# A change to a kernel

A Trainium2 kernel in raw Bass. Each change is traced through the code before it is run; then its result is given, and at the end why.

## The inputs

From the reference program:

~~~python
D_MODEL = 1024
BATCH = 1
SEQ = 256
DEPTH = 1
HEAD_DIM = 64
A_HEADS = 8
B_HEADS = 8
N_SELF_HEADS = A_HEADS + B_HEADS
W_A = A_HEADS * HEAD_DIM
W_B = B_HEADS * HEAD_DIM
MOBA_BLOCK = 256
MOBA_TOPK = 3
MOBA_Q_CHUNK = 64
Q_BLOCK = 128
DSA_KV_RANK = 256
IDX_HEADS = 8
IDX_DIM = 32
DSA_TOPK = 256
REL_BUCKETS = 32
REL_MAX_DIST = 128
X_HEADS = 4
W_X = X_HEADS * HEAD_DIM
MEM_LEN = 256
N_GROUPS = 4
EXPERTS_PER_GROUP = 8
N_EXPERTS = N_GROUPS * EXPERTS_PER_GROUP
EXPERT_TOPK = 2
D_EXPERT = 512
MOE_BLOCK = 256
EPS = 1e-6
NEG = -1e30
OFF_AQ = 0
OFF_AK = OFF_AQ + W_A
OFF_AV = OFF_AK + W_A
OFF_BQ = OFF_AV + W_A
OFF_CKV = OFF_BQ + W_B
OFF_IQ = OFF_CKV + DSA_KV_RANK
OFF_IK = OFF_IQ + IDX_HEADS * IDX_DIM
OFF_IW = OFF_IK + IDX_DIM
OFF_GA = OFF_IW + IDX_HEADS
OFF_GB = OFF_GA + D_MODEL
IN_COLS = OFF_GB + D_MODEL
kernel_name = 'hybrid_moba_dsa_hmoe_block'
_drawn_inputs = setup_inputs
def setup_inputs(seed: int = 0) -> dict:
    key = jax.random.key(seed)
    ks = jax.random.split(key, 26)
    def nrm(k, shape, scale):
        return jax.random.normal(k, shape, jnp.float32) * scale
    def gain(k, shape):
        return 1.0 + 0.02 * jax.random.normal(k, shape, jnp.float32)
    L = DEPTH
    return {
        'x': nrm(ks[0], (BATCH, SEQ, D_MODEL), 1.0),
        'mem': nrm(ks[1], (BATCH, MEM_LEN, D_MODEL), 1.0),
        'rel_bias': nrm(ks[2], (REL_BUCKETS, N_SELF_HEADS), 0.5),
        'final_norm': gain(ks[3], (D_MODEL,)),
        'norm_mix': gain(ks[4], (L, D_MODEL)),
        'w_in': nrm(ks[5], (L, D_MODEL, IN_COLS), D_MODEL ** -0.5),
        'ckv_norm': gain(ks[6], (L, DSA_KV_RANK)),
        'w_uk': nrm(ks[7], (L, DSA_KV_RANK, W_B), DSA_KV_RANK ** -0.5),
        'w_uv': nrm(ks[8], (L, DSA_KV_RANK, W_B), DSA_KV_RANK ** -0.5),
        'w_oa': nrm(ks[9], (L, W_A, D_MODEL), W_A ** -0.5),
        'w_ob': nrm(ks[10], (L, W_B, D_MODEL), W_B ** -0.5),
        'w_out': nrm(ks[11], (L, D_MODEL, D_MODEL), D_MODEL ** -0.5),
        'norm_x': gain(ks[12], (L, D_MODEL)),
        'mem_norm': gain(ks[13], (L, D_MODEL)),
        'wq_x': nrm(ks[14], (L, D_MODEL, W_X), D_MODEL ** -0.5),
        'wk_x': nrm(ks[15], (L, D_MODEL, W_X), D_MODEL ** -0.5),
        'wv_x': nrm(ks[16], (L, D_MODEL, W_X), D_MODEL ** -0.5),
        'wo_x': nrm(ks[17], (L, W_X, D_MODEL), W_X ** -0.5),
        'norm_moe': gain(ks[18], (L, D_MODEL)),
        'w_group': nrm(ks[19], (L, D_MODEL, N_GROUPS), D_MODEL ** -0.5),
        'b_group': nrm(ks[20], (L, N_GROUPS), 0.01),
        'w_router': nrm(ks[21], (L, D_MODEL, N_EXPERTS), D_MODEL ** -0.5),
        'b_router': nrm(ks[22], (L, N_EXPERTS), 0.01),
        'w1': nrm(ks[23], (L, N_EXPERTS, D_MODEL, D_EXPERT), D_MODEL ** -0.5),
        'w3': nrm(ks[24], (L, N_EXPERTS, D_MODEL, D_EXPERT), D_MODEL ** -0.5),
        'w2': nrm(ks[25], (L, N_EXPERTS, D_EXPERT, D_MODEL), D_EXPERT ** -0.5),
    }
def setup_inputs(seed=0):
    import zlib
    import numpy as np
    out = dict(_drawn_inputs(seed))
    spreads = {}
    factors = {'final_norm': 9.034,
     'ckv_norm': 4.828,
     'norm_x': 4.887,
     'mem_norm': 4.769,
     'b_group': 33.496,
     'b_router': 43.473,
     'norm_moe': 8.0}
    for name, (base, spread) in spreads.items():
        noise = np.random.default_rng([zlib.crc32(name.encode()), seed]).standard_normal(out[name].shape)
        drawn = base * np.exp(spread * noise) if base else spread * noise
        out[name] = jnp.asarray(drawn.astype(out[name].dtype))
    for name, factor in factors.items():
        out[name] = (out[name] * factor).astype(out[name].dtype)
    return out
~~~

## The kernel

This version passes the check below. Parts that the changes do not touch are left out, as marked.

~~~python
import math
from contextlib import ExitStack
import numpy as np
import concourse.bass as bass
from concourse import mybir
ALU = mybir.AluOpType
ACT = mybir.ActivationFunctionType
AX_X = mybir.AxisListType.X
F32 = mybir.dt.float32
F32R = mybir.dt.float32r
I32 = mybir.dt.int32
BF16 = mybir.dt.bfloat16
P = 128
T, D = 256, 1024
TT = T // P
# ... lines 16 to 44 left out
RING = 3
# ... lines 46 to 52 left out
SLOT = 4096
SLICE = SLOT // SHARE
# ... lines 55 to 65 left out
def shape_constants():
# ... lines 67 to 78 left out
    for m, n in enumerate(dist):
# ... lines 80 to 86 left out
JOBS = (["iq", "ikw", "ckv", "aq0", "aq1", "ckvT", "ak0", "ak1", "av0", "av1"]
        + [f"ga{i}" for i in range(4)]
        + ["bq0", "bq1", "kb0", "kb1", "vb0", "vb1", "gb0", "gb1", "oa0", "oa1", "gb2", "oa2", "gb3", "oa3"]
# ... lines 90 to 92 left out
CHUNKS = ["ckv_iq", "aq", "ak", "av", "ga0", "ga1", "bq", "uk_uv", "gb0", "gb1",
          "oa", "ob", "kx_qx", "out0", "out1", "vx_ox"]
CHUNK_SLOT = [c % RING for c in range(len(CHUNKS) - 1)] + [6]
LAST_JOB = {"ckv_iq": "ckv", "aq": "aq1", "ak": "ak1", "av": "av1", "ga0": "ga1", "ga1": "ga3",
            "uk_uv": "vb1", "bq": "bq1", "gb0": "gb1", "gb1": "gb3", "oa": "oa3", "ob": "ob3", "out0": "out1",
            "out1": "out3", "kx_qx": "qx", "vx_ox": "xo3"}
PARTS = {"uk_uv": 2, "out0": 2, "out1": 2, "kx_qx": 2, "vx_ox": 2}
assert CHUNK_SLOT[-1] == MOE_SLOTS[-2]
SPLITS = (["iq", "ikw", "ckv", "aq0", "aq1", "ak0", "ak1", "av0", "av1"] + [f"ga{i}" for i in range(4)]
          + ["bq0", "bq1", "gb0", "gb1", "oa0", "oa1", "gb2", "oa2", "gb3", "oa3"]
          + [f"ob{i}" for i in range(4)] + ["km"] + [f"out{i}" for i in range(4)] + ["qx", "vm"])
assert SPLITS.index("qx") % 2 == EARLY_HALF[8] and SPLITS[-1] == "vm"
STEP_JOBS = [("av0", "av1"), ("ga0", "ga1"), ("ga2", "ga3"), ("bq0", "bq1"), (None, "gb0"), ("gb1", "oa0"),
             ("oa1", "gb2"), ("oa2", "gb3"), ("oa3", None)]
POOL_LOW = ()
IKW = 3 * IDX_DIM + IDX_HEADS
def low_parts(name):
    by_pool = name in POOL_LOW
    return by_pool, sum((n in POOL_LOW) == by_pool for n in SPLITS[:SPLITS.index(name) + 1])
def landed(name):
    c = CHUNKS.index(name)
    s = CHUNK_SLOT[c]
    return s, 16 * sum(PARTS.get(CHUNKS[i], 1) for i in range(c + 1) if CHUNK_SLOT[i] == s)
def front_parts(s):
    return sum(PARTS.get(name, 1) for name, slot in zip(CHUNKS, CHUNK_SLOT) if slot == s)
def ring_place(q):
    return q - 1 if q > EXTRA_UNIT else q
def unit_landed(q):
    i = ring_place(q)
    s = MOE_SLOTS[i % MOE_RING]
    return s, 16 * (front_parts(s) + i // MOE_RING + 1)
def again_landed(j):
    i = (ALL_UNITS - 1 - AGAIN_RING + j % AGAIN_RING) % MOE_RING
    s = MOE_SLOTS[i]
    first_time = len(range(i, ALL_UNITS - 1, MOE_RING))
    return s, 16 * (front_parts(s) + first_time + j // AGAIN_RING + 1)
def decoder_layer(nc, x, mem, rel_bias, final_norm, norm_mix, w_in, ckv_norm, w_uk, w_uv, w_oa, w_ob,
                  w_out, norm_x, mem_norm, wq_x, wk_x, wv_x, wo_x, norm_moe, w_group, b_group,
                  w_router, b_router, w1, w3, w2, consts, buckets, below, out):
    with ExitStack() as ctx:
        def sb(name, shape, dt=F32):
# ... lines 134 to 139 stand in the diff
                return early.enter_context(nc.sbuf_tensor(name, shape, F32R))
            o_parts = sb_early("o_parts", [P, 4, 4, T])
            w_high = sb_early("w_high", [P, 2, 2048])
            w_low = sb_early("w_low", [P, 2, 2048])
        oA, oB = (o_parts[:, 0], o_parts[:, 1]), (o_parts[:, 2], o_parts[:, 3])
        tT_high, tT_low = (o_parts[:, i:i + 2].rearrange("p a b t -> p (a b) t") for i in (0, 2))
        slots_late = sb("slots_late", [P, 3, SLOT])
        attn_data = sb("attn_data", [P, 2, SLOT])
        x_sb = sb("x_sb", [P, TT, D])
        xn = sb("xn", [P, TT, D])
        with ExitStack() as early:
            h_high, h_low = (early.enter_context(nc.sbuf_tensor(f"h_{p}", [P, KD, T], F32R)) for p in ("high", "low"))
        slot_last = sb("slot_last", [P, SLOT])
# ... lines 153 to 158 stand in the diff
        ga = slot_mixed[:, 0:2048].rearrange("p (a b) -> p a b", a=KD)
        probT = slot_mixed[:, 2048:3584].rearrange("p (i h c) -> p i h c", i=2, h=2)
        ckvn = slot_mixed[:, 3584:4096].rearrange("p (t r) -> p t r", t=TT)
        slot_extra = sb("slot_extra", [P, SLOT])
        gb = slot_extra[:, 0:2048].rearrange("p (a b) -> p a b", a=KD)
        bias = attn_data[:, 0, :].rearrange("p (h c) -> p h c", h=2 * HEADS)
        aqT, akT = (attn_data[:, 1, i * 1024:(i + 1) * 1024].rearrange("p (a b) -> p a b", a=4) for i in range(2))
# ... lines 166 to 171 stand in the diff
        exact = sb("exact", [P, 4 * P], BF16)
        iw = sb("iw", [P, TT, IDX_HEADS])
        memory_kv_data = sb("memory_kv_data", [P, D])
        kbT = memory_kv_data[:].rearrange("p (a b) -> p a b", a=4)
        kmT = memory_kv_data[:, 0:512].rearrange("p (a b) -> p a b", a=2)
        vm = memory_kv_data[:, 512:1024].rearrange("p (a b) -> p a b", a=2)
        score = sb("score", [P, 3 * P])
        logit = xn[:].rearrange("p a b -> p (a b)")[:, 0:12 * P].rearrange("p (i h c) -> p i h c", i=2, h=2)
        const = sb("const", [P, K_KEPT])
        w_ikw = bqT.rearrange("p a b -> p (a b)")[:, 0:KD * (IDX_DIM + IDX_HEADS)].rearrange("p (k n) -> p k n", k=KD)
        w_rt = sb("w_rt", [P, KD, RT_ROWS])
        b_rt = sb("b_rt", [P, GROUPS + EXPERTS])
        gain = sb("gain", [P, 5, KD])
        qscale = sb("qscale", [P, TT])
        gain_c = sb("gain_c", [P, 2])
        rel_sb = sb("rel_sb", [BUCKETS, 2 * HEADS])
        half = sb("half", [P, 2])
        ssq = sb("ssq", [P, 6, 2])
        var = sb("var", [P, 6, 2])
        ssq_left = sb("ssq_left", [P, 1, 2])
        var_left = sb("var_left", [P, 2])
        rstd = sb("rstd", [P, 6, 2])
        top8 = sb("top8", [P, 2, 8])
        nmax = sb("nmax", [P, 8, 4])
        esum = sb("esum", [P, 8, 4])
        erec = sb("erec", [P, 8, 4])
        xnmax = sb("xnmax", [P, X_HEADS, 2])
        xsum = sb("xsum", [P, X_HEADS, 2])
        xrec = sb("xrec", [P, X_HEADS, 2])
        rs = sb("rs", [P, 4, TT])
        rl = sb("rl", [P, TT, GROUPS + EXPERTS])
        wanted = sb("wanted", [P, TT, 2, 8])
# ... lines 204 to 217 left out
        ckvT = iqT
# ... lines 219 to 232 left out
        actT = flat(vb)[:, 0:D_E].rearrange("p (f s) -> p f s", f=FC)
        selwT = flat(vb)[:, D_E:D_E + T]
# ... lines 235 to 239 left out
        ps = ctx.enter_context(nc.psum_tensor("ps", [P, 8, 512], F32))
# ... lines 241 to 274 left out
        s_done, s_read, max_set, exp_set, prob_set = (
            sem("s_done"), sem("s_read"), sem("max_set"), sem("exp_set"), sem("prob_set"))
        probT_done, probT_copied_a, probT_copied_v = (
            sem("probT_done"), sem("probT_copied_a"), sem("probT_copied_v"))
        o_done, o_copied = sem("o_done"), sem("o_copied")
        gates_set = sem("gates_set")
        merged_set = sem("merged_set")
        resid_set = sem("resid_set")
        xs_done, xmax_set, xexp_set, xprob_set = (
            sem("xs_done"), sem("xmax_set"), sem("xexp_set"), sem("xprob_set"))
        xpT_done, xpT_copied_a, xpT_copied_v = sem("xpT_done"), sem("xpT_copied_a"), sem("xpT_copied_v")
        xresid_set = sem("xresid_set")
        router_set, xturned, xT_copied = sem("router_set"), sem("xturned"), sem("xT_copied")
        rows_done, rows_copied = sem("rows_done"), sem("rows_copied")
        logits_done, rank_done, count_done, count_read, qscale_set = (
            sem("logits_done"), sem("rank_done"), sem("count_done"), sem("count_read"), sem("qscale_set"))
        rexp_asked, rexp_set = sem("rexp_asked"), sem("rexp_set")
        routed, most_set = sem("routed"), sem("most_set")
        sel_set, xe_done, xe_copied, selwT_done, selwT_copied = (
            sem("sel_set"), sem("xe_done"), sem("xe_copied"), sem("selwT_done"), sem("selwT_copied"))
        silu_set, act_set, actT_done, actT_copied = (
            sem("silu_set"), sem("act_set"), sem("actT_done"), sem("actT_copied"))
        y_left_done, y_copied_a, y_copied_v, added = (
            sem("y_left_done"), sem("y_copied_a"), sem("y_copied_v"), sem("added"))
        summed, again_done, fsq, frstd_set, out_written = (
            sem("summed"), sem("again_done"), sem("fsq"), sem("frstd_set"), sem("out_written"))
        left_weighted, left_set = sem("left_weighted"), sem("left_set")
        var_left_set, last_half_in = sem("var_left_set"), sem("last_half_in")
        out_set = [sem(f"out_set{t}") for t in range(TT)]
        dve_step, pool_step = sem("dve_step"), sem("pool_step")
        sel_made, moved = sem("sel_made"), sem("moved")
# ... lines 306 to 311 stand in the diff
            j = JOBS.index(name)
            return j % 2, j // 2 + 1
        def job_computed(eng, name):
            b, n = job(name)
            eng.wait_ge(proj_done[b], n)
            return ps[:, b, :]
        def job_evacuated(eng, name):
            b, n = job(name)
            eng.wait_ge(proj_free[b], n)
        def evacuates(ins, name):
            ins.then_inc(proj_free[job(name)[0]], 1)
        def chunk(name):
            return ring[CHUNK_SLOT[CHUNKS.index(name)]]
        def w512(name):
            return chunk(name).rearrange("p (k n) -> p k n", k=KD)
        def halves(name):
            return chunk(name).rearrange("p (a k n) -> p a k n", a=2, k=KD)
        def weights(name):
            if name in ("iq", "ckv"):
                return "ckv_iq", halves("ckv_iq")[:, ("iq", "ckv").index(name)]
            if name in ("km", "qx"):
                return "kx_qx", halves("kx_qx")[:, ("km", "qx").index(name)]
            if name == "vm":
                return "vx_ox", halves("vx_ox")[:, 0]
            stem, i = name[:-1], int(name[-1])
            if stem in ("oa", "ob"):
                return stem, chunk(stem).rearrange("p (k n) -> p k n", k=4)[:, :, 256 * i:256 * i + 256]
            if stem == "out":
                return f"out{i // 2}", halves(f"out{i // 2}")[:, i % 2]
            c = f"{stem}{i // 2}" if stem in ("ga", "gb") else stem
            return c, w512(c)[:, :, 256 * (i % 2):256 * (i % 2) + 256]
        def part(buf, name):
            k, n = (KD, IKW) if name == "ikw" else weights(name)[1].shape[1:]
            return buf[:, SPLITS.index(name) % 2, 0:k * n].rearrange("p (k n) -> p k n", k=k)
# ... lines 346 to 352 left out
        def chunk_landed(eng, name):
            s, v = landed(name)
            eng.wait_ge(slot_in[s], v)
        def weights_landed(eng, name):
            if name == "ikw":
                eng.wait_ge(ikw_in, 16)
            else:
                chunk_landed(eng, weights(name)[0])
# ... lines 361 to 365 left out
        def low_weights(eng, name):
            eng.wait_ge(split_high, SPLITS.index(name) + 1)
            for (src, low), (_, high) in zip(pieces(name, w_low), pieces(name, w_high)):
                m = eng.tensor_tensor(low, src, high.bitcast(F32), ALU.subtract)
            m.then_inc(low_set[low_parts(name)[0]], 1)
        w_in2, w_out2 = w_in[0], w_out[0]
        block = ctx.enter_context(nc.Block())
        @block.sync
        def _(sp):
            def cols(c0, n):
                return w_in2.rearrange("(k p) n -> p k n", p=P)[:, :, c0:c0 + n]
            def chunk_done(name):
                if name in SPLITS:
                    weights_split(sp, SPLITS[SPLITS.index(name) - 1])
# ... lines 380 to 382 left out
            def fill(name, parts, at=0):
                c = CHUNKS.index(name)
                s = CHUNK_SLOT[c]
                if s < RING and c >= RING:
                    chunk_done(LAST_JOB[CHUNKS[c - RING]])
                for src in parts:
                    n = src.shape[1] * src.shape[2]
                    dst = chunk(name)[:, at:at + n].rearrange("p (k n) -> p k n", n=src.shape[2])
# ... lines 391 to 405 left out
            for i, g in enumerate((mem_norm, norm_x, norm_moe)):
# ... lines 407 to 424 left out
            fill("uk_uv", [w[0].rearrange("(p k) n -> p k n", k=2) for w in (w_uk, w_uv)])
# ... lines 426 to 446 left out
            def load(q):
                step, j = q // MOE_CHUNKS, q % MOE_CHUNKS
                s = MOE_SLOTS[ring_place(q) % MOE_RING]
                if q == 0:
                    for i, signal in enumerate((first_unit_in, slot_in[s])):
                        load_slice(0, 0, i, SLICE // 2, ring[s][:, i * SLOT // 2:(i + 1) * SLOT // 2], signal)
# ... lines 453 to 468 left out
            def load_half(q, half, signal):
                s = MOE_SLOTS[ring_place(q)]
                at = slice(half * SLOT // 2, (half + 1) * SLOT // 2)
                src = expert_weights[2][:, q - 8:q - 7, at]
                sp.dma_start(ring[s][:, at].unsqueeze(1), src).then_inc(signal, 16)
            def load_pair(q, half, signal):
                matrix, i = q % 2, q // 2
                at = slice(half * SLOT // 2, (half + 1) * SLOT // 2)
                src = expert_weights[matrix][:, 2 * half:2 * half + 2, i * SLICE:(i + 1) * SLICE]
                sp.dma_start(ring[MOE_SLOTS[ring_place(q)]][:, at].rearrange("p (e n) -> p e n", e=2), src).then_inc(signal, 16)
            def load_early_pair(q):
                assert CHUNK_SLOT[CHUNKS.index(weights(EARLY_PAIR[q])[0])] == MOE_SLOTS[ring_place(q)]
# ... lines 481 to 492 left out
            assert MOE_SLOTS[0] == 7
            for i in range(1, MOE_RING):
# ... lines 495 to 501 left out
                if s < RING or s == 6:
                    chunk_done(LAST_JOB[[c for c, slot in zip(CHUNKS, CHUNK_SLOT) if slot == s][-1]])
# ... lines 504 to 521 left out
                elif s == 3:
                    weights_split(sp, "vm")
                    for early in (10, 8, 9):
                        load_half(early, EARLY_HALF[early], early_half_in[early])
            for q in range(MOE_RING + 1, ALL_UNITS):
                i = ring_place(q) - MOE_RING
                if i == 0:
                    sp.wait_ge(first_half_used, 1)
                    s = MOE_SLOTS[0]
                    sp.dma_start(ring[s][:, 0:SLOT // 2].unsqueeze(1),
                                 expert_weights[0][:, SHARE:SHARE + 1, 0:SLOT // 2]).then_inc(refill_in, 16)
                    sp.wait_ge(chunk_used, 1)
                    sp.dma_start(ring[s][:, SLOT // 2:].unsqueeze(1),
                                 expert_weights[0][:, SHARE:SHARE + 1, SLOT // 2:]).then_inc(slot_in[s], 16)
# ... lines 536 to 563 left out
        def _(pe):
# ... lines 565 to 587 left out
            def begin(name):
                b, n = job(name)
                if n > 1:
                    pe.wait_ge(proj_free[b], n - 1)
                return ps[:, b, :]
            def end(ins, name):
                ins.then_inc(proj_done[job(name)[0]], 1)
            def columns(name, w, src, blocks, width):
                o = begin(name)
                kk = w.shape[1]
                for i, c in enumerate(blocks):
                    for k in range(kk):
                        m = pe.matmul(o[:, i * width:(i + 1) * width], w[:, k, c * P:(c + 1) * P], src[:, k, :],
                                      start=(k == 0), stop=(k == kk - 1))
                end(m, name)
                return m
            def rows(name, w, src, tiles, c0, n):
                o = begin(name)
                kk = w.shape[1]
                for i, t in enumerate(tiles):
                    for k in range(kk):
                        m = pe.matmul(o[:, i * n:(i + 1) * n], src[:, k, t * P:(t + 1) * P], w[:, k, c0:c0 + n],
                                      start=(k == 0), stop=(k == kk - 1))
                end(m, name)
                return m
            def split_columns(name, src, ready=None):
                o = begin(name)
                wh, wl = part(w_high, name), part(w_low, name)
                kk = wh.shape[1]
                for low in range(2):
                    if low:
                        weights_split(pe, name)
                    else:
                        pe.wait_ge(split_high, SPLITS.index(name) + 1)
                    for i in range(2):
                        c = slice(i * P, i * P + P)
                        for k in range(kk):
                            if ready and i + low == 0:
                                ready(k)
                            for x_ in (src[:1] if low else src):
                                m = pe.matmul(o[:, i * T:(i + 1) * T], (wl if low else wh)[:, k, c], x_[:, k, :],
                                              start=(i + k + low == 0 and x_ is src[0]), stop=(low == 1 and k == kk - 1),
                                              skip_group_check=True)
                end(m, name)
            def split_rows(name, src, ready=None, between=None, inside=None):
                o = begin(name)
                wh, wl = part(w_high, name), part(w_low, name)
                for low in range(2):
# ... lines 636 to 639 left out
                    else:
                        pe.wait_ge(split_high, SPLITS.index(name) + 1)
                    for t in range(TT):
                        for k in range(KD):
# ... lines 644 to 647 left out
                            for x_ in (src[:1] if low else src):
                                m = pe.matmul(o[:, t * 256:(t + 1) * 256], x_[:, k, t * P:(t + 1) * P],
                                              (wl if low else wh)[:, k, :],
                                              start=(t + k + low == 0 and x_ is src[0]), stop=(low == 1 and k == KD - 1),
                                              skip_group_check=True)
                end(m, name)
# ... lines 654 to 668 left out
            o = begin("iq")
            wh, wl = part(w_high, "iq"), part(w_low, "iq")
            for j, (w, x_) in enumerate(((wh, h_high), (wl, h_high), (wh, h_low))):
                for k in range(KD):
# ... lines 673 to 686 left out
                    for i in range(2):
                        m = pe.matmul(o[:, i * T:(i + 1) * T], w[:, k, i * P:i * P + P], x_[:, k, :],
                                      start=(i + k + j == 0), stop=(k == KD - 1 and j == 2), skip_group_check=True)
            end(m, "iq")
            o = begin("ikw")
            pe.wait_ge(split_high, SPLITS.index("ikw") + 1)
            wh, wl = part(w_high, "ikw"), part(w_low, "ikw")
            for j, (w, x_) in enumerate(((wh, h_high), (wh, h_low), (wl, h_high))):
                if j == 2:
                    weights_split(pe, "ikw")
                for k in range(KD):
                    m = pe.matmul(o[0:IKW, 0:T], w[:, k, :], x_[:, k, :], start=(k + j == 0),
                                  stop=(k == KD - 1 and j == 2))
            end(m, "ikw")
            def index_logits(b):
                for rows_of, keys in ((slice(0, P), slice(0, P)), (slice(P, T), slice(0, T))):
                    for h in range(4):
                        q = slice(32 * h, 32 * h + 32)
                        to = slice(rows_of.start, rows_of.start + keys.stop)
                        m = pe.matmul(ps[:, 2 + h, to], iqT[q, b, rows_of], ikT[q, keys], start=True, stop=True)
                m.then_inc(idx_done, 1)
            def first_keys():
                job_evacuated(pe, "iq")
# ... lines 710 to 724 left out
            job_evacuated(pe, "ckv")
            o = begin("ckvT")
# ... lines 727 to 730 left out
            end(m, "ckvT")
            split_columns("ak0", h)
            split_columns("ak1", h)
            def scores(n):
                if n == 0:
                    for name in ("aq0", "aq1", "ak0", "ak1"):
                        job_evacuated(pe, name)
                if n == 4:
                    for name in ("bq0", "bq1", "kb0", "kb1"):
                        job_evacuated(pe, name)
# ... lines 741 to 743 left out
                for rows_of, keys in ((slice(0, P), slice(0, P)), (slice(P, T), slice(0, T))):
                    for h in range(2):
                        r, b = slice(HD * h, HD * h + HD), 2 + 2 * (n % 2) + h
                        to = slice(rows_of.start, rows_of.start + keys.stop)
                        m = pe.matmul(ps[:, b, to], q[r, n % 4, rows_of], k[r, n % 4, keys], start=True, stop=True)
                m.then_inc(s_done, 1)
            def turn_probs(n):
                pe.wait_ge(prob_set, n + 1)
                if n >= 1:
                    pe.wait_ge(o_split, n)
                for h in range(2):
                    if n >= 1:
                        pe.wait_ge((probT_copied_a, probT_copied_v)[h], n)
                    for c in range(3):
                        m = pe.transpose(ps[:, 6 + h, c * P:(c + 1) * P], logit[:, n % 2, h, c * P:(c + 1) * P], ident)
                    m.then_inc(probT_done, 1)
            def weigh(n):
                if n == 0:
                    job_evacuated(pe, "av0")
                    job_evacuated(pe, "av1")
                if n == 4:
                    job_evacuated(pe, "vb0")
                    job_evacuated(pe, "vb1")
                pe.wait_ge(probT_copied_a, n + 1)
                pe.wait_ge(probT_copied_v, n + 1)
                v = av if n < 4 else vb
                c0 = (n % 4) * P
                for t, s, c in ((0, 0, 0), (1, 0, 1), (1, 1, 2)):
                    for h in range(2):
                        r = slice(HD * h, HD * h + HD)
                        m = pe.matmul(ps[r, 6 + t, 3 * P:4 * P], v[:, s, c0 + HD * h:c0 + HD * h + HD],
                                      probT[:, n % 2, h, c * P:(c + 1) * P], start=(s == 0), stop=(s == t),
# ... lines 776 to 788 stand in the diff
                if name == "oa0":
                    pe.wait_ge(o_split, 4)
                split_columns(name, oA if name[:2] == "oa" else h)
            def first_of_b():
                o = begin("ob0")
                pe.wait_ge(split_high, SPLITS.index("ob0") + 1)
                wh, wl = part(w_high, "ob0"), part(w_low, "ob0")
                def products(ks, w, srcs, last=False):
                    for i in range(2):
                        for k in ks:
                            for src in srcs:
                                m = pe.matmul(o[:, i * T:(i + 1) * T], w[:, k, i * P:i * P + P], src[:, k, :],
                                              start=(i + k == 0 and w is wh and src is oB[0]),
                                              stop=(last and k == 3), skip_group_check=True)
                    return m
                products(range(3), wh, oB)
                weigh(7)
                weights_split(pe, "ob0")
                products(range(3), wl, oB[:1])
                pe.wait_ge(o_split, 8)
                products((3,), wh, oB)
                end(products((3,), wl, oB[:1], last=True), "ob0")
            pe.wait_ge(h_low_set, 8)
            split_rows("av0", h)
            scores(0)
            split_rows("av1", h)
            for n in range(1, 9):
                if n == 4:
                    latent()
                ahead, between = STEP_JOBS[n]
                gate_or_a(ahead)
                turn_probs(n - 1)
# ... lines 821 to 837 left out
            def query_products(c, o, ks, low=False):
                for k in ks:
                    if not low and c == 0:
                        h_ready(2)(k)
                    for x_ in ((tT_high,) if low else (tT_high, tT_low)):
                        m = pe.matmul(o[:, 0:T], (qx_low if low else qx_high)[:, k, c * P:c * P + P], x_[:, k, :],
                                      start=(k == 0 and not low and x_ is tT_high), stop=(low and k == KD - 1),
                                      skip_group_check=True)
                return m
            q0 = begin("qx0")
            pe.wait_ge(split_high, SPLITS.index("qx") + 1)
# ... lines 849 to 852 left out
            q1 = begin("qx1")
# ... lines 854 to 859 left out
            end(query_products(0, q0, range(6, KD), low=True), "qx0")
            query_products(1, q1, range(6, KD))
            end(query_products(1, q1, range(6, KD), low=True), "qx1")
            wo = chunk("vx_ox")[:, 2048:4096].rearrange("p (k n) -> p k n", k=2)
            job_evacuated(pe, "km")
            for c in range(2):
                job_evacuated(pe, f"qx{c}")
# ... lines 867 to 885 left out
            job_evacuated(pe, "vm")
            for c in range(2):
                o = begin(f"ox{c}")
# ... lines 889 to 894 left out
                end(m, f"ox{c}")
            chunk_landed(pe, "vx_ox")
# ... lines 897 to 915 left out
            o = begin("xo0")
            for k in range(2):
                job_evacuated(pe, f"ox{k}")
                m = pe.matmul(o, oxT[:, k, 0:P], wo[:, k, 0:512], start=(k == 0), stop=(k == 1))
            end(m, "xo0")
            rows("xo1", wo, oxT, (0,), 512, 512)
# ... lines 922 to 924 left out
            rows("xo2", wo, oxT, (1,), 0, 512)
            turn_for_router(1)
            rows("xo3", wo, oxT, (1,), 512, 512)
# ... lines 928 to 935 left out
            job_evacuated(pe, "xo3")
            job_evacuated(pe, "xo2")
# ... lines 938 to 957 left out
            def expert_step(it, unit, slices_in=False, slices_out=False):
# ... lines 959 to 976 left out
                def gather_first(i):
# ... lines 978 to 980 left out
                    for at, k in enumerate(ks):
# ... lines 982 to 1109 left out
        def _(act):
            def square(src, n, t, junk, signal):
                return act.activation(junk, src, ACT.Square, accum_out=ssq[:, n, t:t + 1]).then_inc(signal, 1)
            def scaled(src, n, t):
                return act.activation(xn[:, t, :].rearrange("p (k q) -> p k q", k=KD),
                                      src.rearrange("p (q k) -> p k q", k=KD), ACT.Copy, scale=rstd[:, n, t:t + 1])
            def split_turned(n, b, g, high):
                act.wait_ge(turn_done, 4 * n + b + 1)
                for k in range(2 * b, 2 * b + 2):
                    m = act.activation(high[:, k, :], turned[:, k, :], ACT.Copy, scale=gain[:, g, k:k + 1])
                m.then_inc(h_high_set, 1)
            def split_weights(u):
# ... lines 1122 to 1125 left out
                for src, dst in pieces(name, w_high):
                    m = act.activation(dst, src, ACT.Copy)
                m.then_inc(split_high, 1)
            def after(name):
                u = SPLITS.index(name) + 2
                if u < len(SPLITS):
                    split_weights(u)
            def copy_job(name, dst, src=None):
                o = job_computed(act, name)
                evacuates(act.activation(dst, o if src is None else src(o), ACT.Copy), name)
# ... lines 1136 to 1138 left out
            for i, signal in enumerate((iq_first_high, split_high)):
                act.wait_ge(iq_in[i], 16)
                act.activation(by_depths(part(w_high, "iq"), i), by_depths(weights("iq")[1], i), ACT.Copy).then_inc(signal, 1)
# ... lines 1142 to 1148 left out
            act.activation(ikT[2 * IDX_DIM:3 * IDX_DIM, :], o[2 * IDX_DIM:3 * IDX_DIM, 0:T], ACT.Copy)
            act.activation(ikT[3 * IDX_DIM:, :], o[2 * IDX_DIM:3 * IDX_DIM, 0:T], ACT.Copy).then_inc(keys_set, 1)
# ... lines 1151 to 1165 left out
            act.activation(mem_sb[:, 0, :], mem_sb[:, 0, :], ACT.Copy, scale=rstd[:, 1, 0:1]).then_inc(mem_scaled[0], 1)
# ... lines 1167 to 1170 left out
            for t in range(TT):
                m = act.activation(ckvn[:, t, :].rearrange("p (k q) -> p k q", k=2),
                                   o[:, t * RANK:(t + 1) * RANK].rearrange("p (q k) -> p k q", k=2),
                                   ACT.Copy, scale=rstd[:, 4, t:t + 1])
# ... lines 1175 to 1179 left out
            for name, buf in (("aq", aqT), ("ak", akT)):
# ... lines 1181 to 1183 left out
                if name == "aq":
                    for b in range(4):
                        split_turned(1, b, 1, mT_high)
                    o = job_computed(act, "ckvT")
                    for r in range(2):
                        m = act.activation(ckvT[:, r, :], o[:, r * T:(r + 1) * T], ACT.Copy, scale=gain_c[:, r:r + 1])
                    evacuates(m, "ckvT")
            def exps(n):
                act.wait_ge(max_set, n + 1)
                for h in range(2):
                    for t in range(TT):
                        seg = slice(0, P) if t == 0 else slice(P, 3 * P)
# ... lines 1196 to 1199 left out
            def copy_probT(n):
# ... lines 1201 to 1203 left out
                act.activation(probT[:, n % 2, 0, :], ps[:, 6, 0:3 * P], ACT.Copy).then_inc(probT_copied_a, 1)
            def copy_o(n):
                act.wait_ge(o_done, n + 1)
                dst = (oA if n < 4 else oB)[0][:, n % 4, :]
                act.activation(dst.rearrange("p (t c) -> p t c", t=TT), ps[:, 6:8, 3 * P:4 * P],
                               ACT.Copy).then_inc(o_copied, 1)
            def gate_job(branch, i):
                o = job_computed(act, f"{branch}{i}")
                buf = ga if branch == "ga" else gb
                m = act.activation(pair(buf, i), o, ACT.Tanh, scale=0.5)
                evacuates(m, f"{branch}{i}")
            def evacuate_job(name):
                if name[0] == "g":
                    gate_job(name[:2], int(name[2]))
                elif name[0] == "b":
                    copy_job(name, pair(bqT, int(name[2])))
            for i in range(2):
                copy_job(f"av{i}", av[:, :, 256 * i:256 * i + 256], by_rows)
                after(f"av{i}")
                if i == 0:
                    exps(0)
            for n in range(1, 9):
                if n == 4:
                    act.wait_ge(exact_set, 1)
                    copy_job("kb0", pair(kbT, 0))
                    copy_job("kb1", pair(kbT, 1))
                    copy_job("vb0", vb[:, 0, :])
                    copy_job("vb1", vb[:, 1, :])
                ahead, between = STEP_JOBS[n]
                if ahead:
                    evacuate_job(ahead)
                    after(ahead)
                copy_probT(n - 1)
                if n < 8:
                    exps(n)
                if between:
                    evacuate_job(between)
# ... lines 1241 to 1246 stand in the diff
                act.activation(pair(h_high, i), pair(ga, i), ACT.Copy).then_inc(merge_high, 1)
            copy_job("km", kmT.rearrange("p a b -> p (a b)"))
            after("km")
            act.wait_ge(small_in, 16 * 5)
            for i in range(4):
                if i < 3:
                    after(f"out{i}")
                if i:
                    split_turned(2, i - 1, 2, tT_high)
            act.wait_ge(resid_set, 4)
            square(x_sb[:, 0, :], 2, 0, xn[:, 0, :], squares[0])
            split_turned(2, 3, 2, tT_high)
            after("out3")
            for c in range(2):
                copy_job(f"qx{c}", qxT[:, c, :], lambda o: o[:, 0:T])
            def cross_exp(h):
                act.wait_ge(xmax_set, h + 1)
                for t in range(TT):
                    m = act.activation(xprob[:, h, t, :], ps[:, 2 + h, t * MEM:(t + 1) * MEM], ACT.Exp,
                                       scale=qscale[:, t:t + 1], bias=xnmax[:, h, t:t + 1],
                                       accum_out=xsum[:, h, t:t + 1])
                m.then_inc(xexp_set, 1)
            def cross_copy(h):
                act.wait_ge(xpT_done, h + 1)
                act.activation(xprobT[:, h].rearrange("p a b -> p (a b)"), ps[:, 6, :], ACT.Copy).then_inc(xpT_copied_a, 1)
            cross_exp(0)
            cross_exp(1)
            cross_exp(2)
            cross_exp(3)
            cross_copy(0)
            copy_job("vm", vm.rearrange("p a b -> p (a b)"))
# ... lines 1278 to 1280 left out
            for i in range(4):
                act.wait_ge(xturned, i + 1)
                act.activation(xT[:, 4 * (i % 2):4 * (i % 2) + 4, (i // 2) * P:(i // 2 + 1) * P],
                               ps[:, 2 + i, :].rearrange("p (k t) -> p k t", k=4), ACT.Copy).then_inc(xT_copied, 1)
# ... lines 1285 to 1287 left out
            act.activation(logit_rows[:, 0, :], ps[:, 6, 0:P], ACT.Copy).then_inc(rows_copied, 1)
# ... lines 1289 to 1295 left out
            def expert_step(it):
                act.wait_ge(selwT_done, it + 2)
                act.wait_ge(added, it + 1)
                act.activation(selwT, ps[:, 7, 0:T], ACT.Copy).then_inc(selwT_copied, 1)
# ... lines 1300 to 1303 left out
                act.activation(y_sb[:, 0:512], ps[:, 4, :], ACT.Copy).then_inc(y_copied_a, 1)
# ... lines 1305 to 1327 left out
            for t in range(TT):
                act.wait_ge(frstd_set, t + 1)
                act.wait_ge(left_weighted, t + 1)
                act.activation(xn[:, t, 0:512], xn[:, t, 0:512], ACT.Copy, scale=rstd[:, 5, t:t + 1]).then_inc(left_set, 1)
        @block.vector
        def _(dve):
# ... lines 1334 to 1345 left out
            def split_turned(i, b, g, high, low):
# ... lines 1347 to 1350 left out
                for k in range(2 * b, 2 * b + 2):
                    m = dve.scalar_tensor_tensor(low[:, k, :], turned[:, k, :], gain[:, g, k:k + 1],
                                                 high[:, k, :].bitcast(F32), ALU.mult, ALU.subtract)
                m.then_inc(h_low_set, 1)
            def after(name):
                u = SPLITS.index(name) + 2
# ... lines 1357 to 1373 left out
            for i in range(2):
                dve.wait_ge((iq_first_high, split_high)[i], 1)
                dve.tensor_tensor(by_depths(part(w_low, "iq"), i), by_depths(weights("iq")[1], i),
                                  by_depths(part(w_high, "iq"), i).bitcast(F32),
                                  ALU.subtract).then_inc((iq_first_low, low_set[0])[i], 1)
# ... lines 1379 to 1400 left out
            for b in range(2):
                dve.wait_ge(relu_set, b + 1)
                for h in range(4):
                    if b + h:
                        wait_marked()
                    for t in range(TT):
                        seg = slice(0, P) if t == 0 else slice(P, 3 * P)
# ... lines 1408 to 1420 left out
            segs = (slice(0, P), slice(P, 3 * P))
# ... lines 1422 to 1465 left out
                dve.tensor_copy(probT[:, n % 2, 1, :], ps[:, 7, 0:3 * P]).then_inc(probT_copied_v, 1)
            def split_o(n):
                dve.wait_ge(o_copied, n + 1)
                high, low = oA if n < 4 else oB
                dve.tensor_tensor(low[:, n % 4, :].rearrange("p (t c) -> p t c", t=TT), ps[:, 6:8, 3 * P:4 * P],
                                  high[:, n % 4, :].bitcast(F32).rearrange("p (t c) -> p t c", t=TT),
                                  ALU.subtract).then_inc(o_split, 1)
            def pair(buf, i):
                return buf[:, 2 * i:2 * i + 2, :].rearrange("p a b -> p (a b)")
            def evacuate_a(name):
                if name and name[:2] == "oa":
                    o = job_computed(dve, name)
                    part_a = pair(ga, int(name[2]))
                    evacuates(dve.tensor_tensor(part_a, o, part_a, ALU.mult), name)
            logits(0)
            after("av0")
            normalise(0)
            after("av1")
            for n in range(1, 9):
                ahead, between = STEP_JOBS[n]
                evacuate_a(ahead)
                copy_probT(n - 1)
                if n < 8:
                    logits(n)
                if ahead:
                    after(ahead)
                if n < 8:
                    normalise(n)
                if n == 5:
                    dve.wait_ge(gates_set, 1)
                evacuate_a(between)
# ... lines 1497 to 1502 stand in the diff
                evacuates(dve.tensor_tensor(pair(gb, i), o, pair(gb, i), ALU.mult), f"ob{i}")
                job_evacuated(dve, f"ob{i}")
                job_evacuated(dve, f"oa{i}")
                dve.tensor_tensor(pair(ga, i), pair(ga, i), pair(gb, i), ALU.add).then_inc(merge_added, 1)
                after(f"ob{i}")
                dve.wait_ge(merge_high, i + 1)
                dve.tensor_tensor(pair(h_low, i), pair(ga, i), pair(h_high, i).bitcast(F32),
                                  ALU.subtract).then_inc(merged_set, 1)
            after("km")
            def add_residual(name, part_x, signal, shaped=lambda o: o):
                o = job_computed(dve, name)
                evacuates(dve.tensor_tensor(part_x, shaped(o), part_x, ALU.add), name)
                job_evacuated(dve, name)
                dve.sem_inc(signal, 1)
            dve.wait_ge(small_in, 16 * 5)
            dve.memset(w_rt[:, :, N_RT:], 0.0)
            dve.tensor_tensor(both_halves, ident[:, 0:N_RT], ident[:, RT_ROWS:RT_ROWS + N_RT], ALU.add)
            dve.tensor_tensor(w_rt[:, :, 0:N_RT], w_rt[:, :, 0:N_RT],
                              gain[:, 4, :].unsqueeze(2).to_broadcast([P, KD, N_RT]), ALU.mult).then_inc(router_set, 1)
            for i in range(4):
                add_residual(f"out{i}", x_sb[:, :, 256 * i:256 * i + 256], resid_set,
                             lambda o: o.rearrange("p (t n) -> p t n", t=TT))
                if i < 3:
                    after(f"out{i}")
                if i:
                    split_turned(2, i - 1, 2, tT_high, tT_low)
            square(x_sb[:, 1, :], 2, xn[:, 1, :])
            split_turned(2, 3, 2, tT_high, tT_low)
            after("out3")
            for t in range(TT):
                dve.wait_ge(rstd_set[t], 3)
# ... lines 1534 to 1592 left out
            dve.tensor_tensor(rt[:, 12, :, 0:GROUPS], group, wanted[:, :, 0, 0:1].to_broadcast([P, TT, GROUPS]),
                              ALU.subtract)
            dve.tensor_tensor(rt[:, 10], em, wanted[:, :, 1, 0:1].to_broadcast([P, TT, EXPERTS]),
                              ALU.subtract).then_inc(rexp_asked, 1)
# ... lines 1597 to 1615 left out
            def expert_step(it, experts, r, first=False):
# ... lines 1617 to 1623 left out
                if first:
                    dve.tensor_copy(place, rank).then_inc(moved, 1)
                    for i, (bank, ks) in enumerate(FIRST_GATHERS):
# ... lines 1627 to 1655 left out
            for it in range(STEPS):
                expert_step(it, slice(it * SHARE, it * SHARE + SHARE), 0, first=(it == 0))
# ... lines 1658 to 1677 left out
        def _(pool):
# ... lines 1679 to 1684 left out
            def of_d_model(n):
                for t in range(TT):
                    pool.wait_ge(squares[t], n + 1)
                    inverse_rms(n, slice(t, t + 1), D, rstd_set[t])
# ... lines 1689 to 1692 left out
            inverse_rms(4, slice(0, 2), RANK, crstd_set)
# ... lines 1694 to 1696 left out
            def finish_gates(buf, branch):
                for i in range(4):
                    job_evacuated(pool, f"{branch}{i}")
# ... lines 1700 to 1731 left out
~~~

## The check

Each version is built for the chip and then run in the instruction-level simulator with its race detector on. The run must end, and the outputs must be finite and agree with the reference within bounds. A version can fail by a data race, a semaphore race, a deadlock, NaN or inf, wrong values, a read of memory that it has not written, or a refusal by the build. The simulator fills memory that was never written with NaN and refuses most reads of bytes that still belong to an earlier tile. The race detector takes semaphore waits and drains, with what follows from them, as order. Queue order serves between TensorE's matmuls and transposes, except in the row-tile case below; on another engine it does not order a compute instruction's write after an earlier compute instruction's read, whatever the distance. It also counts as data races, when nothing orders them, two engines on one PSUM bank and 32-partition quadrant, reads included; two matmuls from different row tiles of one tiling mode into one bank and quadrant; and two Pool instructions in which different Q7 cores both read or both write the same 16 partitions, the cores being counted from each operand's start partition. A wait on an engine's compute instruction covers its earlier compute instructions. Most reads of SBUF or PSUM bytes last written under another tensor's name are refused, padding included.

## Change 1, to the kernel above

~~~diff
--- before.py
+++ after.py
@@ -134,6 +134,10 @@
             return ctx.enter_context(nc.sbuf_tensor(name, shape, dt))
         def sem(name):
             return ctx.enter_context(nc.semaphore(name))
+        with ExitStack() as early:
+            assert CHUNK_SLOT[CHUNKS.index("uk_uv")] == 1
+            early.enter_context(nc.sbuf_tensor("place_0", [P, SLOT], F32))
+            latent_w = early.enter_context(nc.sbuf_tensor("latent_w", [P, 2, 2, 2, 512], F32R))
         slots_own = sb("slots_own", [P, RING, SLOT])
         with ExitStack() as early:
             def sb_early(name, shape):
@@ -153,6 +157,9 @@
         with ExitStack() as early:
             mT_high, mT_low = (early.enter_context(nc.sbuf_tensor(f"mT_{p}", [P, KD, T], F32R)) for p in ("high", "low"))
         slot_spare = sb("slot_spare", [P, SLOT])
+        with ExitStack() as early:
+            early.enter_context(nc.sbuf_tensor("mixed_first", [P, 3584], F32))
+            latent_x_high = early.enter_context(nc.sbuf_tensor("latent_x_high", [P, 2, T], F32R))
         slot_mixed = sb("slot_mixed", [P, SLOT])
         ring = ([slots_own[:, i, :] for i in range(RING)] + [slots_late[:, i, :] for i in range(3)]
                 + [attn_data[:, i, :] for i in range(2)] + [slot_last[:], slot_spare[:], slot_mixed[:]])
@@ -166,6 +173,8 @@
         av = attn_data[:, 1, 3072:4096].rearrange("p (a b) -> p a b", a=TT)
         bqT = slot_extra[:, 2048:3072].rearrange("p (a b) -> p a b", a=4)
         vb = slot_extra[:, 3072:4096].rearrange("p (a b) -> p a b", a=TT)
+        with ExitStack() as early:
+            latent_x_low = early.enter_context(nc.sbuf_tensor("latent_x_low", [P, 2, T], F32R))
         iqT = sb("iqT", [P, 2, T])
         with ExitStack() as early:
             ikT = early.enter_context(nc.sbuf_tensor("ikT", [P, T], F32))
@@ -306,6 +315,7 @@
         exact_in, exact_set = sem("exact_in"), sem("exact_set")
         first_done, first_copied = sem("first_done"), sem("first_copied")
         ikw_in = sem("ikw_in")
+        latent_high, latent_low = sem("latent_high"), sem("latent_low")
         iw_turned, keys_set, iw_scaled = sem("iw_turned"), sem("keys_set"), sem("iw_scaled")
         chunk_asked = sem("chunk_asked")
         def job(name):
@@ -776,13 +786,25 @@
                                       skip_group_check=True)
                 m.then_inc(o_done, 1)
             def latent():
-                job_evacuated(pe, "ckvT")
-                chunk_landed(pe, "uk_uv")
-                w = chunk("uk_uv")[:, 0:2048].rearrange("p (a k n) -> p a k n", a=2, k=2)
-                columns("kb0", w[:, 0], ckvT, (0, 1), T)
-                columns("kb1", w[:, 0], ckvT, (2, 3), T)
-                rows("vb0", w[:, 1], ckvT, (0,), 0, 512)
-                rows("vb1", w[:, 1], ckvT, (1,), 0, 512)
+                pe.wait_ge(latent_low, 1)
+                (wh, wl), (xh, xl) = (latent_w[:, 1], latent_w[:, 0]), (latent_x_high, latent_x_low)
+                products = ((wh, xh), (wh, xl), (wl, xh))
+                for i in range(2):
+                    o = begin(f"kb{i}")
+                    for c in range(2):
+                        to = slice((2 * i + c) * P, (2 * i + c + 1) * P)
+                        for r in range(2):
+                            for j, (w, x_) in enumerate(products):
+                                m = pe.matmul(o[:, c * T:(c + 1) * T], w[:, 0, r, to], x_[:, r, :],
+                                              start=(r + j == 0), stop=(r == 1 and j == 2))
+                    end(m, f"kb{i}")
+                for t in range(TT):
+                    o = begin(f"vb{t}")
+                    for r in range(2):
+                        for j, (w, x_) in enumerate(products):
+                            m = pe.matmul(o, x_[:, r, t * P:(t + 1) * P], w[:, 1, r, :],
+                                          start=(r + j == 0), stop=(r == 1 and j == 2))
+                    end(m, f"vb{t}")
             def gate_or_a(name):
                 if name is None:
                     return
@@ -1241,6 +1263,11 @@
                 copy_o(n - 1)
                 if between:
                     after(between)
+                if n == 2:
+                    chunk_landed(act, "uk_uv")
+                    act.activation(latent_w[:, 1], chunk("uk_uv")[:, 0:2048].rearrange("p (a k n) -> p a k n", a=2, k=2), ACT.Copy)
+                    job_evacuated(act, "ckvT")
+                    act.activation(latent_x_high[:], ckvT[:], ACT.Copy).then_inc(latent_high, 1)
             for i in range(4):
                 after(f"ob{i}")
                 act.wait_ge(merge_added, i + 1)
@@ -1497,6 +1524,12 @@
                 split_o(n - 1)
                 if between:
                     after(between)
+                if n == 2:
+                    dve.wait_ge(latent_high, 1)
+                    dve.tensor_tensor(latent_w[:, 0], chunk("uk_uv")[:, 0:2048].rearrange("p (a k n) -> p a k n", a=2, k=2),
+                                      latent_w[:, 1].bitcast(F32), ALU.subtract)
+                    dve.tensor_tensor(latent_x_low[:], ckvT[:], latent_x_high[:].bitcast(F32),
+                                      ALU.subtract).then_inc(latent_low, 1)
             dve.wait_ge(gates_set, 2)
             for i in range(4):
                 o = job_computed(dve, f"ob{i}")
~~~

### Trace

1. The diff, hunk by hunk.
- Hunk 1: `place_0` [P, 4096] and `latent_w` [P,2,2,2,512] F32R, freed before `slots_own`.
- Hunk 2: `mixed_first` [P, 3584] and `latent_x_high` [P,2,T] F32R, freed before `slot_mixed`.
- Hunk 3: `latent_x_low` [P,2,T] F32R, freed before `iqT`.
- Hunk 4: semaphores `latent_high`, `latent_low`.
- Hunk 5: PE `latent()` loses `job_evacuated(pe, "ckvT")` and `chunk_landed(pe, "uk_uv")`, gains `wait_ge(latent_low, 1)`; three F32R products per depth into banks 0 and 1.
- Hunk 6: ScalarE at n == 2 writes `latent_w[:, 1]` and `latent_x_high`.
- Hunk 7: VectorE at n == 2 writes `latent_w[:, 0]` and `latent_x_low`.

2. Where the new names lie. Each `early` stack frees its tensors, so the next `sb` starts at the same address, as with `h_high` before `slot_last`.
- `latent_w` is 2·2·2·512 = 4096 elements after 4096 of `place_0`: it is `slots_own[:, 1]`, ring slot 1. `CHUNKS.index("uk_uv")` = 7, 7 % 3 = 1; the assert holds.
- `latent_w[:, 0]` (low) = elements 0:2048 of slot 1, the bytes of the uk_uv data itself. `latent_w[:, 1]` (high) = 2048:4096.
- `latent_x_high` = `slot_mixed[:, 3584:4096]`, the bytes of `ckvn`.
- `latent_x_low` = `iqT` = `ckvT`, 512 elements.
All temporary groups are no larger than the tensors that follow them (8192 ≤ 12288, 4096 = 4096, 512 = 512), so SBUF does not grow.

3. ScalarE write of `latent_w[:, 1]`. Who last touched slot 1, 2048:4096? Slot 1 holds chunks 1 "aq", 4 "ga0", 7 "uk_uv", 10 "oa", 13 "out0". "ga0" fills all 4096 elements and is read by ScalarE (`split_weights`) and by the low split on VectorE. The uk_uv fill writes 2·(2·512) = 2048 elements, after `chunk_done(LAST_JOB["ga0"])` = `chunk_done("ga1")`. Printed: `weights_split(sp, SPLITS[index - 1])`, the split of ga0; the rest, lines 380 to 382, is left out. Job ga1 reads columns 256:512 of each depth row of 512, which includes elements below 2048, so the fill has to follow the ga1 split for its own bytes. The new write sits behind `chunk_landed(act, "uk_uv")`: slot 1, value 16·(1+1+2) = 64, and so inherits whatever the fill waited on. The low split of ga1 is one instruction set covering all depths, so 2048:4096 is covered by the same wait. No unordered reader shows here.

4. ScalarE write of `latent_x_high` over `ckvn`. The last reader of `ckvn` is PE job "ckvT" (lines 727 to 730 left out). ScalarE did `job_computed(act, "ckvT")` long before the loop, which orders the write after those reads. The read of `ckvT[:]` follows ScalarE's own write: `job_evacuated(act, "ckvT")` waits on `proj_free[1]` ≥ 3 (index 5, bank 1, n = 3), raised by `evacuates(m, "ckvT")` on the last activation. `ckvT` was written under the name `iqT` and is read under it. `probT` ends at 3584, so there is no overlap with it.

5. VectorE in-place splits. `dve.wait_ge(latent_high, 1)` covers both ScalarE activations, since the increment sits on the second. Through it come the DMA landing and the `ckvT` write.
- First: out `latent_w[:, 0]`, in0 the same bytes under `slots_own`, same shape [P,2,2,512], same order. One instruction, exact overlap. ScalarE's read of these bytes is complete by `latent_high`.
- Second: out `latent_x_low`, in0 `ckvT`, again the same bytes and order. ScalarE's read of `ckvT` is the incrementing instruction.
The two instructions share no bytes. Both inputs start at partition 0. F32R outputs on both engines with `.bitcast(F32)` reads have the form of `split_turned` and `low_weights`; three free dims at most.

6. Is `ckvT` or the uk_uv chunk read afterwards under the old name? The only printed reader was the old `latent()`. The new one reads `latent_w`, `latent_x_high`, `latent_x_low`, each fully written under its own name in steps 3 to 5. The name check is met.

7. The removed PE waits. `latent_low` ≥ 1 follows `latent_high`, which follows both removed conditions. `begin` still waits for the bank. JOBS indices: bq0 14, bq1 15, kb0 16, kb1 17, vb0 18, vb1 19, gb0 20. kb0 waits `proj_free[0]` ≥ 8 (bq0), as before.

8. Deadlock at the new waits? ScalarE stalls at the end of n == 2 until uk_uv lands. SP order: "bq" (chunk 6, slot 0) needs `chunk_done("av1")`; uk_uv needs `chunk_done("ga1")`. ScalarE issues split u+2 in `after`: ga0 after av0, ga1 after av1, ga2 and ga3 in n = 1, bq0 after ga2 and bq1 after ga3 in n = 2. So ScalarE already needed the bq chunk at n == 2, before the new block. Job ga1 is computed and evacuated in n = 1, and both its splits come earlier. Nothing that uk_uv needs lies after the end of n == 2. VectorE waits at its own end of n == 2 for `latent_high`: ScalarE's n == 2 needs `max_set` ≥ 3 and the low split of ga3; VectorE raises the first in `logits(2)` and issued the second in n = 1's `after("ga1")`. Both precede its wait. PE reaches `latent()` at n == 4. The chain has no cycle.

9. PSUM groups. kb0: c = 0 writes bank 0 columns 0:256 with six matmuls, start at r + j == 0; c = 1 writes 256:512 with a fresh start. The Trainium skill, PSUM — Partial Sum Buffer, states that a first matmul clears the bits of the whole bank but not the data, and warns against two open groups. Group c = 0 has stopped before c = 1 starts, so its sums stay. Columns: i = 0 takes 0:128, 128:256; i = 1 takes 256:384, 384:512, matching blocks (0,1) and (2,3). vb: stationary [128,128], moving [128,512], one bank. In kb `w` is stationary, in vb `x_`; the products are wh·xh + wh·xl + wl·xh in both. The dropped low·low term is the one `split_columns` drops too, and is second order in the rounding remainder.

10. Later writers of the aliased bytes.
- Slot 1: "oa" is filled after `chunk_done("vb1")`. "vb1" is not in SPLITS, so the wait is in lines 380 to 382, left out. The chunk's only reader before was PE up to job vb1; a wait on that job now covers PE's reads of both halves and, through `latent_low`, the ScalarE and VectorE accesses. The "oa" DMA writes all 4096 elements under `slots_own` before its readers.
- `slot_mixed[3584:]` as ring slot 10: refilled with expert weights (lines left out). PE reads it at n == 4, before `weigh(3)` to `weigh(7)` read `probT` in the same slot, so a refill ordered after the last `probT` read also follows these.
- `iqT` bytes: the last PE read is still job vb1. Further aliases, lines 219 to 232, are left out.

11. Weighing. No printed line gives an unordered pair, a foreign-name read, a cycle or a broken group. The riskiest new access is ScalarE's write of `latent_w[:, 1]` over the ga0 weights in slot 1, closed by `chunk_landed(act, "uk_uv")` at value 64; next come the in-place VectorE writes, closed by `dve.wait_ge(latent_high, 1)`. The remaining doubt lies in the unprinted tail of `chunk_done` and in unprinted aliases of `ckvn` and `iqT`. The version should pass.

Verdict before the run: it passes the check (chance of passing: 80 in 100).

### Result

The version passed the check. It also gave the right result on a Trainium2 chip.

## Why change 1 passed

A near version read memory that it had not written, or went out of bounds:

~~~text
RuntimeError: Attempt to read data for sbuf tensor latent_w (id: 7) accessed memory that's potentially conflicting with
  - slots_own (line 134, 
~~~

From that version to this one:

~~~diff
--- before.py
+++ after.py
@@ -1266,5 +1266,5 @@
                 if n == 2:
                     chunk_landed(act, "uk_uv")
-                    act.activation(latent_w[:, 1], latent_w[:, 0].bitcast(F32), ACT.Copy)
+                    act.activation(latent_w[:, 1], chunk("uk_uv")[:, 0:2048].rearrange("p (a k n) -> p a k n", a=2, k=2), ACT.Copy)
                     job_evacuated(act, "ckvT")
                     act.activation(latent_x_high[:], ckvT[:], ACT.Copy).then_inc(latent_high, 1)
@@ -1527,5 +1527,6 @@
                 if n == 2:
                     dve.wait_ge(latent_high, 1)
-                    dve.tensor_tensor(latent_w[:, 0], latent_w[:, 0].bitcast(F32), latent_w[:, 1].bitcast(F32), ALU.subtract)
+                    dve.tensor_tensor(latent_w[:, 0], chunk("uk_uv")[:, 0:2048].rearrange("p (a k n) -> p a k n", a=2, k=2),
+                                      latent_w[:, 1].bitcast(F32), ALU.subtract)
                     dve.tensor_tensor(latent_x_low[:], ckvT[:], latent_x_high[:].bitcast(F32),
                                       ALU.subtract).then_inc(latent_low, 1)
~~~

`latent_w` is allocated behind `place_0` and freed, so it occupies elements 4096 to 8191 of the bytes that `slots_own` then takes: ring slot 1, where "uk_uv" lands (index 7, 7 % 3 = 1). `fill` writes through `chunk(name)`, so those bytes were last written under the name `slots_own`. The check's rule decides the case: most reads of bytes last written under another tensor's name are refused.

The near version read the landed weights as `latent_w[:, 0].bitcast(F32)`, on ScalarE and again on VectorE, before anything had written that half under `latent_w`. The message names that pair: a read of `latent_w` conflicting with `slots_own`. It names no instruction; the ScalarE activation is likely the one refused, since VectorE waits on `latent_high`.

This version reads `chunk("uk_uv")[:, 0:2048]` in both places, under the name the DMA wrote. `latent_w[:, 1]` is written by ScalarE before VectorE reads it, behind `dve.wait_ge(latent_high, 1)`. `latent_w[:, 0]` is written by VectorE before TensorE reads it, behind `pe.wait_ge(latent_low, 1)`.

Both versions address the same 2048 elements in the same order, behind the same `chunk_landed(act, "uk_uv")`. The near version's refusal is therefore likely the checker's alone; no run of it on a chip is shown.

The trace in hindsight. The forecast was right. Steps 2, 5 and 6 decided it: the chunk is read under `slots_own`, and each new name is written before its first read. Step 11 ranked the ScalarE write over the ga0 weights as riskiest; the near version failed on the name rule of step 6.

Step 8's "the low split of ga3" recounts as true: ScalarE's `after("ga3")` splits bq1, SPLITS index 14, which shares its half with ga3, index 12.

Steps 3, 8 and 10 rested on left-out lines: the tail of `chunk_done`, `split_weights`, the aliases of `iqT` and `ckvn`. The pass settles these for the check.

To carry over. When a change lays a new tensor name over an existing buffer, check for each read which name last wrote those bytes: data that a DMA delivered is read under the DMA's name until an instruction has rewritten it under the new one.
